# A change to a kernel

A Trainium2 kernel in raw Bass. Each change is traced through the code before it is run; then its result is given, and at the end why.

## The inputs

From the reference program:

~~~python
D_MODEL = 2048
BATCH = 1
SEQ = 256
DEPTH = 1
CHUNK = 64
Q_BLOCK = 128
SB_HEADS = 8
SB_HEAD_DIM = 128
D_SB = SB_HEADS * SB_HEAD_DIM
D_CONV = D_MODEL // 2
CONV_WIDTH = 31
D_FF = 4 * D_MODEL
EPS = 1e-6
IN_SPLITS = (D_SB, D_SB, D_SB, D_CONV, D_CONV, D_MODEL, D_MODEL)
D_IN = sum(IN_SPLITS)
MEM_LEN = 256
RMS_EPS = 1e-6
DN_HEAD_DIM = 128
DN_WIDTH = D_MODEL // 2
DN_HEADS = DN_WIDTH // DN_HEAD_DIM
DN_CONV = 4
DN_CHUNK = 64
RW_HEAD_DIM = 64
RW_WIDTH = D_MODEL - DN_WIDTH
RW_HEADS = RW_WIDTH // RW_HEAD_DIM
RW_DECAY_LORA = 64
RW_AAA_LORA = 64
RW_GATE_LORA = 128
RW_GN_EPS = 64e-5
DN_COLS = 4 * DN_WIDTH + 2 * DN_HEADS
RW_COLS = 3 * RW_WIDTH + RW_DECAY_LORA + RW_AAA_LORA + RW_GATE_LORA
IN_COLS = DN_COLS + RW_COLS
XA_HEADS = 4
XA_HEAD_DIM = 128
XA_WIDTH = XA_HEADS * XA_HEAD_DIM
FFN_HIDDEN = 4 * D_MODEL
_drawn_inputs = setup_inputs
def setup_inputs(seed=0):
    out = dict(first_inputs(seed))
    for name, value in second_inputs(seed + 1).items():
        if name != "x":
            out[name + "_2"] = value
    return out
def setup_inputs(seed=0):
    import zlib
    import numpy as np
    out = dict(_drawn_inputs(seed))
    spreads = {}
    factors = {'g_conv_ln': 3.865,
     'b_conv_ln': 4.654,
     'g_post_mix': 3.362,
     'g_pre_mlp': 3.772,
     'g_post_mlp': 4.06,
     'mix_norm_w_2': 4.854,
     'dn_norm_w_2': 64.0,
     'rw_w2_2': 64.0,
     'rw_a0_2': 5.393,
     'rw_a2_2': 5.964,
     'rw_k_k_2': 64.0,
     'rw_k_a_2': 8.0,
     'rw_ln_w_2': 175.908,
     'rw_ln_b_2': 200.0,
     'xa_norm_w_2': 42.911,
     'mem_norm_w_2': 43.053,
     'ffn_norm_w_2': 35.328,
     'final_norm_w_2': 21.082}
    for name, (base, spread) in spreads.items():
        noise = np.random.default_rng([zlib.crc32(name.encode()), seed]).standard_normal(out[name].shape)
        drawn = base * np.exp(spread * noise) if base else spread * noise
        out[name] = jnp.asarray(drawn.astype(out[name].dtype))
    for name, factor in factors.items():
        out[name] = (out[name] * factor).astype(out[name].dtype)
    return out
~~~

## The kernel

This version passes the check below. Parts that the changes do not touch are left out, as marked.

~~~python
from contextlib import ExitStack
import numpy as np
import concourse.bass as bass
from concourse import mybir
F32 = mybir.dt.float32
F32R = mybir.dt.float32r
ALU = mybir.AluOpType
ACT = mybir.ActivationFunctionType
AX = mybir.AxisListType
P = 128
T = 256
D = 2048
DT = D // P
EPS = 1e-6
PAD = 4
COLS = T + PAD
BW = 256
KG = 4
RING = 4
# ... lines 20 to 47 left out
    before = (i[:, None] < i[None, :]).astype(np.float32)
# ... lines 49 to 62 left out
class Gemm:
    def __init__(self, plan, name, w, k, n0, n, x, kind, dst, x_from=0, bias=None, k0=0, apart=P):
        self.name, self.w, self.n0, self.x, self.kind, self.dst = name, w, n0, x, kind, dst
        self.k0, self.x_from, self.bias, self.apart = k0, x_from, bias, apart
        self.groups = k // (P * KG)
        self.blocks = n // BW
        self.b0, self.s0, self.sum0, self.sq0 = plan.blocks, plan.slabs, plan.sums, plan.squares
        self.unroll = 4 if self.groups == 1 else 2
        self.turn = self.unroll * self.groups
        plan.blocks += self.blocks
        plan.slabs += self.blocks * self.groups
        plan.sums += self.blocks if kind != "store" else 0
        plan.squares += self.blocks if kind == "relu2" else 0
        plan.stages.append(self)
        assert self.s0 % RING == 0 and self.turn % RING == 0
    def slab(self, i, block, j):
        o = block * self.groups + j
        return o % RING, self.s0 // RING + i * (self.turn // RING) + o // RING, self.s0 + i * self.turn + o
class Steps:
    def __init__(self, sem, names):
        self.sem, self.names, self.n = sem, names, 0
    def at(self, name, r=0):
        return r * len(self.names) + self.names.index(name) + 1
    def done(self, ins, name, r=0):
        self.n += 1
        assert self.at(name, r) == self.n, (name, r, self.names[(self.n - 1) % len(self.names)])
        ins.then_inc(self.sem, 1)
    def wait(self, eng, name, r=0):
        eng.wait_ge(self.sem, self.at(name, r))
# ... lines 92 to 95 left out
def build_program(nc, a, out):
    plan = Plan()
    ctx = ExitStack()
    with ctx:
# ... lines 100 to 107 left out
        def sem(name):
            return ctx.enter_context(nc.semaphore(name))
# ... lines 110 to 112 left out
        half = at("half", [P, 2, T], F32)
        sq = at("sq", [P, 2, T], F32)
        rs = at("rs", [P, T], F32)
        sq_sum = at("sq_sum", [P, T], F32)
        resid = at("resid", [P, DT, T], F32)
        xa_at = top[0]
        xa = at("xa", [P, DT, 2 * T], F32R)
        xb_at = top[0]
        xb = at("xb", [P, DT, 2 * T], F32R)
        work_at = top[0]
        work = at("work", [P, 64, COLS], F32)
        cst = at("cst", [P, len(CONSTS), P], F32)
        vec = at("vec", [P, NV1 + NV2], F32)
        small = at("small", [P, 144], F32)
# ... lines 127 to 130 left out
        def const(name):
            return cst[:, CONSTS.index(name), :]
        def v1(name, i=0):
            return vec[:, V1[name] + i:V1[name] + i + 1]
        pg = ctx.enter_context(nc.psum_tensor("pg", [P, 2, 2, 2 * T], F32))
        p4 = ctx.enter_context(nc.psum_tensor("p4", [P, 4, 512], F32))
        ps = [p4[:, n] for n in range(4)]
# ... lines 138 to 140 left out
        g_qkv = Gemm(plan, "qkv", w_in, D, 0, 3072, xa, "store", (work, TQ, PAD), bias=V1["b_in"])
        g_gsb = Gemm(plan, "gate_sb", w_in, D, 5120, 2048, xa, "store", (work, TGS, PAD), bias=V1["b_in"] + 40)
        g_gcv = Gemm(plan, "gate_cv", w_in, D, 7168, 2048, xa, "store", (work, TGC, PAD), bias=V1["b_in"] + 56)
# ... lines 144 to 149 stand in the diff
            down = Gemm(plan, f"down{p}", a["w_down"], D, 0, D, xb, "add" if p else "store", (work, 16, PAD), k0=p * D)
            ff1 += [up, down]
        consts_in = sem("consts_in")
        resid_in = [sem(f"resid_in{n}") for n in range(4)]
        raw_in = [sem(f"raw_in{n}") for n in range(RING)]
        hi_ready = sem("hi_ready")
        lo_ready = sem("lo_ready")
        slab_used = sem("slab_used")
        half_out = sem("half_out")
        evacuated = sem("evacuated")
        summed = sem("summed")
        squared, rounded = sem("squared"), sem("rounded")
        x_ready = sem("x_ready")
        norm_sq, norm_used, norm_sum = sem("norm_sq"), sem("norm_used"), sem("norm_sum")
        norm_rs, norm_nx, norm_hi = sem("norm_rs"), sem("norm_nx"), sem("norm_hi")
        norm_res = sem("norm_res")
        dve_seq, act_seq = sem("dve_seq"), sem("act_seq")
        glu_sig, glu_u = sem("glu_sig"), sem("glu_u")
        att_z, att_zs, att_ln, att_sp, att_s, att_t = [sem("att_" + n) for n in ("z", "zs", "ln", "sp", "s", "t")]
        att_a, att_vt, att_o, att_hi, att_lo, att_vp = [sem("att_" + n) for n in ("a", "vt", "o", "hi", "lo", "vp")]
        conv_done, gates_done, merged_hi, merged = sem("conv_done"), sem("gates_done"), sem("merged_hi"), sem("merged")
        ln_sum, ln_mid, ln_sq, ln_var, ln_std = [sem("ln_" + n) for n in ("sum", "mid", "sq", "var", "std")]
# ... lines 172 to 177 stand in the diff
            ins.then_inc(dve_seq, 1)
            nc.vector.wait_ge(dve_seq, seq["dve"])
        def act_link(ins):
            seq["act"] += 1
            ins.then_inc(act_seq, 1)
            nc.scalar.wait_ge(act_seq, seq["act"])
        def run_blocks(eng, n, unroll, body, after=None, each=None):
# ... lines 185 to 198 left out
        def load_weights(sp, g):
            w = g.w.rearrange("(k p) n -> p k n", p=P)
            def block(i, v):
                first = sp.snap(g.n0 + (i * g.unroll + v) * BW) if not isinstance(i, int) else g.n0 + (i * g.unroll + v) * BW
                for j in range(g.groups):
                    slot, turn, s = g.slab(i, v, j)
                    k = g.k0 // P + j * KG
                    sp.wait_ge(lo_ready, s + 1)
                    sp.dma_start(raw[:, slot], w[:, k:k + KG, bass.ds(first, BW)]).then_inc(raw_in[slot], 16)
            run_blocks(sp, g.blocks, g.unroll, block)
        def split_hi(act, g, i, v, each=None):
            for j in range(g.groups):
# ... lines 211 to 213 left out
                nc.scalar.activation(hi[:, slot], raw[:, slot], ACT.Copy).then_inc(hi_ready, 1)
                if each:
                    each()
        def take_half(act, g, i, v):
            b = g.b0 + i * g.unroll + v
            par = (g.b0 + v) % 2
            act.wait_ge(slab_used, g.slab(i, v, g.groups - 1)[2] + 1 + RING)
            act.wait_ge(evacuated, b + 2)
            if g.bias is None:
                nc.scalar.activation(half[:, :, :], pg[:, par, :, T:2 * T], ACT.Copy).then_inc(half_out, 1)
            else:
                for t in range(2):
                    c = g.bias + 2 * (i * g.unroll + v) + t
                    ins = nc.scalar.activation(half[:, t], pg[:, par, t, T:2 * T], ACT.Identity,
                                               bias=vec[:, bass.ds(c, 1)])
                ins.then_inc(half_out, 1)
        def gemm_act(act, g, after=None, follows=None, each=None):
            def block(i, v):
                split_hi(act, g, i, v + 1, each)
                take_half(act, g, i, v)
            run_blocks(act, g.blocks - 1, g.unroll, block, after, each)
            if follows:
                split_hi(act, follows, 0, 0, each)
            n = g.blocks - 1
            take_half(act, g, n // g.unroll, n % g.unroll)
            if after:
                after(n)
        def split_lo(dve, g, i, v, each=None):
            for j in range(g.groups):
                slot, turn, s = g.slab(i, v, j)
                dve.wait_ge(hi_ready, s + 1)
                nc.vector.tensor_tensor(lo[:, slot], raw[:, slot], hi[:, slot].bitcast(F32),
                                        ALU.subtract).then_inc(lo_ready, 1)
                if each:
                    each()
        def evacuate(dve, g, i, v):
            t = i * g.unroll + v
            par = (g.b0 + v) % 2
            into, tile, off = g.dst
            dve.wait_ge(half_out, g.b0 + t + 1)
            psum = pg[:, par, :, 0:T]
            place = into[:, bass.ds(tile + 2 * t, 2), off:off + T]
            if g.kind == "store":
                nc.vector.tensor_tensor(place, psum, half[:, :, :], ALU.add).then_inc(evacuated, 1)
                return
            own = g.sum0 + t + 1
            if g.kind in ("add", "mult"):
                nc.vector.tensor_tensor(half[:, :, :], psum, half[:, :, :], ALU.add).then_inc(summed, 1)
                dve.wait_ge(summed, own)
# ... lines 263 to 268 stand in the diff
            nc.vector.scalar_tensor_tensor(out=sq[:, :, :], in0=sq[:, :, :], scalar=0.0, in1=sq[:, :, :],
                                           op0=ALU.max, op1=ALU.mult).then_inc(squared, 1)
            dve.wait_ge(squared, own_sq)
            nc.vector.tensor_copy(place, sq[:, :, :]).then_inc(rounded, 1)
            dve.wait_ge(rounded, own_sq)
            rest = into[:, bass.ds(tile + 2 * t, 2), T:2 * T]
            nc.vector.tensor_tensor(rest, sq[:, :, :], place.bitcast(F32), ALU.subtract).then_inc(evacuated, 1)
        def gemm_dve(dve, g, after=None, follows=None, each=None):
            def block(i, v):
                split_lo(dve, g, i, v + 1, each)
                evacuate(dve, g, i, v)
            run_blocks(dve, g.blocks - 1, g.unroll, block, after, each)
            if follows:
                split_lo(dve, follows, 0, 0, each)
            n = g.blocks - 1
            evacuate(dve, g, n // g.unroll, n % g.unroll)
            if after:
                after(n)
        def gemm_pe(pe, g, after=None, x_tiles=None, of=None, each=None):
            def block(i, v, waits=False):
                par = (g.b0 + v) % 2
# ... lines 290 to 296 stand in the diff
                        pe.wait_ge(x_ready, x_tiles + KG * (j + 1))
                    for t in range(2):
                        c = t * g.apart
                        for k in range(KG):
# ... lines 301 to 306 stand in the diff
                    ins.then_inc(slab_used, 1)
                    if each:
                        each()
            if x_tiles is not None or of:
                for v in range(g.unroll):
                    block(0, v, waits=(v == 0))
                    if after:
# ... lines 314 to 320 stand in the diff
            if n or k >= 2:
                act.wait_ge(norm_used, DT * n + k - 1)
            nc.scalar.activation(sq[:, k % 2], src[:, tile0 + k, off:off + T], ACT.Square).then_inc(norm_sq, 1)
        def norm_act(act, n, src, off, tile0, ready, k0=0):
            act_link(nc.scalar.activation(small[:, 140:141], const("ones")[:, 0:1], ACT.Ln))
            for k in range(k0, DT):
# ... lines 327 to 332 stand in the diff
            else:
                act.wait_ge(norm_used, DT * (n + 1))
            act_link(nc.scalar.activation(rs[:, :], ps[0][:, 0:T], ACT.Ln, scale=1.0 / D, bias=EPS))
            nc.scalar.activation(rs[:, :], rs[:, :], ACT.Exp, scale=-0.5).then_inc(norm_rs, 1)
        def squares_beside(act, g, n, src, off, tile0):
            def after(m):
                if m:
                    act.wait_ge(evacuated, g.b0 + m + 2)
# ... lines 341 to 349 stand in the diff
                    ins = nc.gpsimd.tensor_tensor(sq_sum[:, :], sq_sum[:, :], sq[:, k % 2], ALU.add)
                else:
                    if POOLED.index(n):
                        pool.wait_ge(norm_sum, POOLED.index(n))
                    ins = nc.gpsimd.tensor_copy(sq_sum[:, :], sq[:, 0])
                ins.then_inc(norm_used, 1)
        def norm_total(pe, n):
            pe.wait_ge(norm_used, DT * (n + 1))
            nc.tensor.matmul(ps[0][:, 0:T], lhsT=const("ones"), rhs=sq_sum[:, :], start=True, stop=True).then_inc(norm_sum, 1)
        def norm_split_act(act, m, x, tmp=half, k0=0, k1=DT):
            for k in range(k0, k1):
                act.wait_ge(norm_nx, DT * m + k + 1)
                nc.scalar.activation(x[:, k, 0:T], tmp[:, k % 2], ACT.Copy).then_inc(norm_hi, 1)
        def norm_pe(pe, n, k0=0, k1=DT):
            for k in range(k0, k1):
                pe.wait_ge(norm_sq, DT * n + k + 1)
                ins = nc.tensor.matmul(ps[0][:, 0:T], lhsT=const("ones"), rhs=sq[:, k % 2],
                                       start=(k == 0), stop=(k == DT - 1))
                ins.then_inc(norm_used, 1)
        def norm_rs_dve(dve, n):
            dve.wait_ge(norm_rs, n + 1)
        def norm_split_dve(dve, m, x, src, off, tile0, gain, x_tiles, tmp=half, k0=0, k1=DT):
            for k in range(k0, k1 + 1):
                if k < k1:
                    if k >= 2:
                        dve.wait_ge(x_ready, x_tiles + k - 1)
                    nc.vector.scalar_tensor_tensor(out=tmp[:, k % 2], in0=src[:, tile0 + k, off:off + T],
                                                   scalar=gain(k), in1=rs[:, :], op0=ALU.mult,
                                                   op1=ALU.mult).then_inc(norm_nx, 1)
                if k > k0:
                    dve.wait_ge(norm_hi, DT * m + k)
# ... lines 381 to 398 stand in the diff
        def conv(dve, lot):
            for c, j in lot:
                acc, x = work[:, TY + c, PAD:COLS], u[:, c, j:j + T]
# ... lines 402 to 415 left out
        def att_pe(pe, m):
# ... lines 417 to 427 left out
            if m % 2 == 0:
# ... lines 429 to 438 left out
                nc.tensor.transpose(ps[2][:, P:T], v[:, P:T], const("ident")).then_inc(att_vp, 1)
# ... lines 440 to 443 left out
                nc.tensor.matmul(ps[1][:, P:T], lhsT=const("ones"), rhs=la[:, T:3 * P], start=False,
                                 stop=True).then_inc(att_s, 1)
        def att_act(act, m):
            h = m // 2
            if m % 2 == 0 and h > 0:
                act.wait_ge(att_o, h)
                nc.scalar.activation(xb[:, h - 1, 0:T], ps[3][:, 0:T], ACT.Copy).then_inc(att_hi, 1)
            if h >= SB_H:
                return
            if m % 2 == 0:
# ... lines 454 to 456 left out
                nc.scalar.activation(vt[:, :, :], ps[2][:, 0:T].rearrange("p (a b) -> p a b", a=2),
                                     ACT.Copy).then_inc(att_vt, 1)
# ... lines 459 to 461 left out
                nc.scalar.activation(la[:, :], la[:, :], ACT.Ln, bias=1.0).then_inc(att_ln, 1)
            else:
                act.wait_ge(att_t, h + 1)
                nc.scalar.activation(la[:, :], zs[:, :], ACT.Exp).then_inc(att_a, 1)
        def att_dve(dve, m):
            h = m // 2
            if m % 2 == 0 and h > 0:
                dve.wait_ge(att_hi, h)
                nc.vector.tensor_tensor(xb[:, h - 1, T:2 * T], ps[3][:, 0:T], xb[:, h - 1, 0:T].bitcast(F32),
                                        ALU.subtract).then_inc(att_lo, 1)
# ... lines 472 to 481 left out
                nc.vector.tensor_tensor(diag(la), diag(la), both("before"), ALU.mult).then_inc(att_sp, 1)
# ... lines 483 to 493 left out
                    ins = nc.tensor.matmul(ps[0][:, 0:T], lhsT=const("ones"), rhs=work[:, TY + c, PAD:COLS],
                                           start=(c == 0), stop=(c == 7))
# ... lines 496 to 499 left out
                    ins = nc.tensor.matmul(ps[1][:, 0:T], lhsT=const("ones"), rhs=work[:, 16 + c, PAD:COLS],
                                           start=(c == 0), stop=(c == 7))
                ins.then_inc(ln_var, 1)
        def ln_act(act, m):
# ... lines 504 to 506 left out
            if m == 2:
                act.wait_ge(ln_var, 1)
                act_link(nc.scalar.activation(rs[:, :], ps[1][:, 0:T], ACT.Ln, scale=1.0 / CV, bias=EPS))
                nc.scalar.activation(rs[:, :], rs[:, :], ACT.Exp, scale=-0.5).then_inc(ln_std, 1)
            if m == 3:
                act.wait_ge(ln_y, 1)
                for c in range(8):
                    ins = nc.scalar.activation(work[:, 16 + c, PAD:COLS], work[:, TY + c, PAD:COLS], ACT.Sigmoid,
                                               scale=v1("g_conv_ln", c), bias=v1("b_conv_ln", c))
                ins.then_inc(ln_sig, 1)
            if m == 5:
                act.wait_ge(ln_f, 1)
                nc.scalar.activation(xb[:, 8:16, 0:T], conv_y, ACT.Copy).then_inc(ln_hi, 1)
        def ln_dve(dve, m):
            if m == 0:
                dve.wait_ge(ln_sum, 1)
                nc.vector.scalar_tensor_tensor(out=conv_y, in0=ps[0][:, None, 0:T].to_broadcast([P, 8, T]),
                                               scalar=-1.0 / CV, in1=conv_y, op0=ALU.mult,
                                               op1=ALU.add).then_inc(ln_mid, 1)
# ... lines 526 to 536 left out
            if m == 6:
                dve.wait_ge(ln_hi, 1)
                nc.vector.tensor_tensor(xb[:, 8:16, T:2 * T], conv_y, xb[:, 8:16, 0:T].bitcast(F32),
                                        ALU.subtract).then_inc(x_ready, 16)
# ... lines 541 to 543 left out
        def merge_act(act, m):
            if m >= 0:
                act.wait_ge(merged, m + 1)
                nc.scalar.activation(pair(xa, m), pair(gates(TGS), m), ACT.Copy).then_inc(merged_hi, 1)
        def merge_dve(dve, m):
            if m >= 1:
                dve.wait_ge(merged_hi, m)
                nc.vector.tensor_tensor(pair(xa, m - 1, T, 2 * T), pair(gates(TGS), m - 1),
                                        pair(xa, m - 1).bitcast(F32), ALU.subtract).then_inc(x_ready, 2)
            if m < 8:
                dve.wait_ge(evacuated, g_cvo.b0 + m + 3)
                nc.vector.tensor_tensor(pair(gates(TGS), m), pair(gates(TGS), m), pair(gates(TGC), m),
                                        ALU.add).then_inc(merged, 1)
        def blocks_out(eng, g):
            eng.wait_ge(evacuated, g.b0 + g.blocks + 2)
        def v2(name, i=0):
            c = NV1 + V2[name] + i
            return vec[:, c:c + 1]
        w2in = a["w_in_2"]
        DQ, DK, DV, DZ, RR, RK, RV, RL, RG, GA, GB = 0, 8, 16, 24, 32, 40, 48, 56, 57, 58, 59
        g_dn = Gemm(plan, "dn", w2in, D, 0, 4096, xa, "store", (work, DQ, PAD))
# ... lines 565 to 572 stand in the diff
        ff2 = []
        for p in range(FF_PIECES):
            ff2 += [Gemm(plan, f"w1_{p}", a["ffn_w1_2"], D, p * D, D, xa, "relu2", (xb, 0, 0)),
                    Gemm(plan, f"w2_{p}", a["ffn_w2_2"], D, 0, D, xb, "add", (resid, 0, 0), k0=p * D)]
        def over(name, shape, region, byte):
            start = {"xa": xa_at, "xb": xb_at, "work": work_at}[region]
            return at(name, shape, F32, start + byte)
# ... lines 580 to 613 left out
        rw_mat = {n: over("rw_" + n, [P, 8, P], "xa", 16384 + 4096 * i) for i, n in enumerate(("ba", "ka", "br", "kr"))}
        rw_lw = over("rw_lw", [P, 1024], "xa", 16384)
        rw_g2 = over("rw_g2", [P, 1024], "xa", 20480)
# ... lines 617 to 623 stand in the diff
        xm = small[:, 120:136]
        inv_pe = [x + s_ for l in range(LEVELS) for x in ([f"t{l}", f"u{l}"] if l else ["t0"]) for s_ in "ab"]
        inv_dve = ["m0a", "m0b", "m1a", "u0a", "m1b", "u0b"]
# ... lines 627 to 758 left out
        def l2_pe(pe, m):
            h = m - 9
            if 0 <= h < DN_H:
                L2.act.wait(pe, "sq", h)
                if h >= 2:
                    L2.act.wait(pe, "root", h - 2)
                L2.pe.done(nc.tensor.matmul(ps[h % 2], lhsT=const("ones"), rhs=sq[:, :, :].rearrange("p a b -> p (a b)"),
                                            start=True, stop=True), "sum", h)
# ... lines 767 to 1024 left out
        def step_of(gen):
            return lambda: next(gen, None)
        def rest_of(gen):
            for _ in gen:
                pass
# ... lines 1030 to 1096 left out
        def rwp_act(act):
# ... lines 1098 to 1112 left out
            for j in range(8):
                ins = nc.scalar.activation(rw_d[:, j], rw_a[:, j], ACT.Identity, scale=v2("rw_k_a_2", j),
                                           bias=omka[:, j:j + 1])
# ... lines 1116 to 1137 left out
                ins = nc.vector.tensor_tensor_scan(rw_c[:, c, 4:132], const("ones"), rw_c[:, c, 4:132], 0.0, ALU.mult,
                                                   ALU.add)
# ... lines 1140 to 1153 left out
            RP.dve.done(nc.vector.tensor_tensor(rw_kk[:, :, :], rw_kk[:, :, :], rw_root, ALU.mult), "kk")
# ... lines 1155 to 1200 left out
        def rw_pe(pe, r):
# ... lines 1202 to 1213 left out
            place = lambda hh: (2 * r + hh // 2, 64 * (hh % 2))
# ... lines 1215 to 1271 left out
        def rw_act(act, r):
# ... lines 1273 to 1281 left out
            for c in range(2):
# ... lines 1283 to 1288 left out
                if not c:
                    RW.pe.wait(act, "st", r)
                    for j in range(2):
                        ins = nc.scalar.activation(rw_st[:, j], st_bank[:, 64 * j:64 * j + 64], ACT.Copy,
                                                   scale=fac[:, 2 * r + j:2 * r + j + 1])
# ... lines 1294 to 1321 left out
        RN = Trio("rwn", ["mean", "var", "gate"], ["mid", "y1", "y3", "y4", "lo"], ["sq", "ln", "root", "hi"])
        def rwn_pe(pe):
# ... lines 1324 to 1326 left out
            RN.act.wait(pe, "sq")
            RN.pe.done(eight("ones_head", rw_d), "var")
            yield
            RN.act.wait(pe, "ln")
            pe.wait_ge(lora_in, 16 * 3)
            for j in range(8):
                ins = nc.tensor.matmul(all4[:, j], lhsT=rw_g2[:, j * P:(j + 1) * P], rhs=work[:, RG, PAD:COLS], start=True,
# ... lines 1334 to 1343 stand in the diff
            yield
            RN.pe.wait(act, "var")
            RN.act.done(nc.scalar.activation(rw_a[:, :, :], all4, ACT.Ln, scale=1.0 / RW_D, bias=64e-5), "ln")
            RN.act.wait(act, "ln")
            RN.act.done(nc.scalar.activation(rw_a[:, :, :], rw_a[:, :, :], ACT.Exp, scale=-0.5), "root")
# ... lines 1349 to 1365 stand in the diff
                                                       op1=ALU.add), "mid")
            yield
            yield
            RN.act.wait(dve, "root")
# ... lines 1370 to 1374 left out
            RN.dve.wait(dve, "y1")
            RN.dve.done(nc.vector.tensor_tensor(rw_r, rw_r, rw_bn[:, :, :], ALU.add), "y3")
            RN.dve.wait(dve, "y3")
            RN.pe.wait(dve, "gate")
            RN.dve.done(nc.vector.tensor_tensor(rw_r, rw_r, all4, ALU.mult), "y4")
            yield
# ... lines 1381 to 1392 stand in the diff
            blocks_out(pe, g_xq)
            for h in range(XA_H):
                for m in range(2):
# ... lines 1396 to 1441 left out
        def _(sp):
            for n in range(4):
                sp.dma_start(resid[:, 4 * n:4 * n + 4], a["x"][:, 4 * n:4 * n + 4]).then_inc(resid_in[n], 16)
# ... lines 1445 to 1452 left out
            sp.wait_ge(out_done, 64)
        @block.gpsimd
        def _(pool):
# ... lines 1456 to 1472 stand in the diff
            norm_act(act, 0, resid, 0, 0, lambda e, k: e.wait_ge(resid_in[k // 4], 16))
            split_hi(act, g_glu, 0, 0)
            norm_split_act(act, 0, xa)
# ... lines 1476 to 1482 left out
            blocks_out(act, g_gcv)
            nc.scalar.activation(gates(TGS), gates(TGS), ACT.Sigmoid).then_inc(gates_done, 1)
            nc.scalar.activation(gates(TGC), gates(TGC), ACT.Sigmoid).then_inc(gates_done, 1)
# ... lines 1486 to 1494 stand in the diff
            norm_act(act, 3, work, PAD, 16, lambda e, k: blocks_out(e, ff1[-1]), DT - 2)
            norm_act(act, 4, resid, 0, 0, lambda e, k: e.wait_ge(norm_res, DT + k + 1))
            norm_split_act(act, 2, xa)
# ... lines 1498 to 1504 left out
            rwp_first_act(act)
            rest_of(core)
            rwp_act(act)
# ... lines 1508 to 1528 stand in the diff
            dve.sem_inc(slab_used, RING)
            dve.sem_inc(evacuated, 2)
            dve_link(nc.vector.memset(u[:, :, 0:UPAD], 0.0))
# ... lines 1532 to 1543 left out
            gemm_dve(dve, g_gsb, beside, follows=g_gcv)
            gemm_dve(dve, g_gcv, lambda m: beside(m + 8), follows=g_sbo)
            att_dve(dve, 16)
            dve.wait_ge(gates_done, 2)
# ... lines 1548 to 1562 stand in the diff
            gemm_dve(dve, g_dn, conv_l2, follows=g_gab)
            gemm_dve(dve, g_gab, lambda m: conv_l2(16), follows=g_rw)
            core = dn_core(dve, gates_dve, dn_dve, dnf_dve)
            dve_link(nc.vector.tensor_scalar(omka, vec[:, NV1 + V2["rw_k_a_2"]:NV1 + V2["rw_k_a_2"] + 8], -1.0, 1.0,
                                             ALU.mult, ALU.add))
            gemm_dve(dve, g_rw, lambda m: shift_dve(dve, m), follows=g_oa, each=step_of(core))
            rest_of(core)
            rwp_dve(dve)
# ... lines 1571 to 1591 stand in the diff
        @block.tensor
        def _(pe):
            pe.wait_ge(consts_in, 32)
# ... lines 1595 to 1599 left out
            att_pe(pe, 16)
            pe.wait_ge(att_lo, SB_H)
            gemm_pe(pe, g_sbo, lambda m: ln_pe(pe, m))
# ... lines 1603 to 1616 stand in the diff
            rest_of(core)
            rwp_pe(pe)
            RP.dve.wait(pe, "t3")
            RP.act.wait(pe, "t2")
            for r in range(4):
                rw_pe(pe, r)
            DF.dve.wait(pe, "lo")
# ... lines 1624 to 1644 stand in the diff
    from concourse import mybir as _mybir
    from concourse.bass_utils import run_bass_kernel_spmd as _run
    def tiles(x):
# ... lines 1648 to 1657 left out
    }
    for name in ("w_in", "w_sb_out", "w_conv_out", "w_o", "w_up", "w_down", "w_in_2", "w_out_2", "xa_wq_2", "xa_wk_2",
                 "xa_wv_2", "xa_wo_2", "ffn_w1_2", "ffn_w2_2", "rw_w2_2", "rw_a2_2", "rw_g2_2"):
# ... lines 1661 to 1666 stand in the diff
    return _np.ascontiguousarray(r.results[0]["out"].T).reshape(1, T, D)
~~~

## The check

Each version is built for the chip and then run in the instruction-level simulator with its race detector on. The run must end, and the outputs must be finite and agree with the reference within bounds. A version can fail by a data race, a semaphore race, a deadlock, NaN or inf, wrong values, a read of memory that it has not written, or a refusal by the build. The simulator fills memory that was never written with NaN and refuses most reads of bytes that still belong to an earlier tile.

## Change 1, to the kernel above

~~~diff
--- before.py
+++ after.py
@@ -144,6 +144,8 @@
         g_sbo = Gemm(plan, "sb_out", a["w_sb_out"], D // 2, 0, D, xb, "mult", (work, TGS, PAD))
         g_cvo = Gemm(plan, "conv_out", a["w_conv_out"], D // 2, 0, D, xb, "mult", (work, TGC, PAD), x_from=8)
         g_wo = Gemm(plan, "w_o", a["w_o"], D, 0, D, xa, "store", (work, 16, PAD))
+        g_mk = Gemm(plan, "mem_k", a["xa_wk_2"], D, 0, 512, xb, "scaled", (work, 0, PAD))
+        g_mv = Gemm(plan, "mem_v", a["xa_wv_2"], D, 0, 512, xb, "scaled", (work, 4, PAD))
         ff1 = []
         for p in range(FF_PIECES):
             up = Gemm(plan, f"up{p}", a["w_up"], D, p * D, D, xa, "relu2", (xb, 0, 0))
@@ -172,6 +174,9 @@
         ln_y, ln_sig, ln_f, ln_hi = [sem("ln_" + n) for n in ("y", "sig", "f", "hi")]
         out_ready, out_done = sem("out_ready"), sem("out_done")
         masks_in, mem_in = sem("masks_in"), sem("mem_in")
+        mem_sq, mem_sum, mem_rs, mem_hi, kv_out, kv_in = [sem(n) for n in ("mem_sq", "mem_sum", "mem_rs", "mem_hi",
+                                                                           "kv_out", "kv_in")]
+        MEM, MEM_SQ, MEM_SUM, MEM_RS, ADD_TMP = 32, 48, 50, 51, 52
         seq = {"dve": 0, "act": 0}
         def dve_link(ins):
             seq["dve"] += 1
@@ -263,6 +268,13 @@
                 nc.vector.tensor_tensor(place, place, half[:, :, :],
                                         ALU.add if g.kind == "add" else ALU.mult).then_inc(evacuated, 1)
                 return
+            if g.kind == "scaled":
+                nc.vector.tensor_tensor(half[:, :, :], psum, half[:, :, :], ALU.add).then_inc(summed, 1)
+                dve.wait_ge(summed, own)
+                dve.wait_ge(mem_rs, 1)
+                nc.vector.tensor_tensor(place, half[:, :, :], work[:, MEM_RS, None, PAD:COLS].to_broadcast([P, 2, T]),
+                                        ALU.mult).then_inc(evacuated, 1)
+                return
             own_sq = g.sq0 + t + 1
             nc.vector.tensor_tensor(sq[:, :, :], psum, half[:, :, :], ALU.add).then_inc(summed, 1)
             dve.wait_ge(summed, own)
@@ -290,7 +302,7 @@
                 pe.wait_ge(evacuated, g.b0 + i * g.unroll + v + 1)
                 for j in range(g.groups):
                     slot, turn, s = g.slab(i, v, j)
-                    pe.wait_ge(lo_ready, s + 1 + RING)
+                    pe.wait_ge(hi_ready, s + 1)
                     if waits and of:
                         pe.wait_ge(evacuated, of.b0 + KG // 2 * (j + 1) + 2)
                     elif waits:
@@ -301,6 +313,11 @@
                             kk = g.x_from + j * KG + k
                             nc.tensor.matmul(pg[:, par, t, :], lhsT=hi[:, slot, k, c:c + P], rhs=g.x[:, kk, :],
                                              start=(j == 0 and k == 0), stop=False)
+                    pe.wait_ge(lo_ready, s + 1 + RING)
+                    for t in range(2):
+                        c = t * g.apart
+                        for k in range(KG):
+                            kk = g.x_from + j * KG + k
                             ins = nc.tensor.matmul(pg[:, par, t, 0:T], lhsT=lo[:, slot, k, c:c + P],
                                                    rhs=g.x[:, kk, 0:T], start=False,
                                                    stop=(j == g.groups - 1 and k == KG - 1))
@@ -314,7 +331,7 @@
                         after(v)
                 rest = g.blocks - g.unroll
                 run_blocks(pe, rest, g.unroll, lambda i, v: block(i + 1, v),
-                           (lambda t: after(t + g.unroll)) if after else None)
+                           (lambda t: after(t + g.unroll)) if after else None, each)
             else:
                 run_blocks(pe, g.blocks, g.unroll, block, after, each)
         def square_tile(act, n, k, src, off, tile0):
@@ -327,6 +344,15 @@
                 ready(act, k)
                 square_tile(act, n, k, src, off, tile0)
             norm_root(act, n)
+        def norm_act_steps(act, n, src, off, tile0, ready):
+            act_link(nc.scalar.activation(small[:, 140:141], const("ones")[:, 0:1], ACT.Ln))
+            for k in range(DT):
+                ready(act, k)
+                square_tile(act, n, k, src, off, tile0)
+                if k % 2:
+                    yield
+            norm_root(act, n)
+            yield
         def norm_root(act, n):
             if n in POOLED:
                 act.wait_ge(norm_sum, POOLED.index(n) + 1)
@@ -341,9 +367,46 @@
                     for k in (2 * m - 2, 2 * m - 1):
                         square_tile(act, n, k, src, off, tile0)
             return after
-        POOLED = (1, 3, 6, 7, 8)
-        def norm_pool(pool, n):
+        POOLED = (1, 3, 5, 6, 7)
+        def mem_pool(pool, k):
+            if not k:
+                pool.wait_ge(mem_in, 16)
+            square = work[:, MEM_SQ + k % 2, PAD:COLS]
+            if k >= 2:
+                pool.wait_ge(mem_sum, k - 1)
+            nc.gpsimd.tensor_tensor(square, work[:, MEM + k, PAD:COLS], work[:, MEM + k, PAD:COLS], ALU.mult).then_inc(mem_sq, 1)
+            pool.wait_ge(mem_sq, k + 1)
+            total = work[:, MEM_SUM, PAD:COLS]
+            if k:
+                pool.wait_ge(mem_sum, k)
+                ins = nc.gpsimd.tensor_tensor(total, total, square, ALU.add)
+            else:
+                ins = nc.gpsimd.tensor_copy(total, square)
+            ins.then_inc(mem_sum, 1)
+        def mem_act(act, k):
+            if not k:
+                act.wait_ge(mem_in, 16)
+                blocks_out(act, g_cvo)
+            nc.scalar.activation(xb[:, k, 0:T], work[:, MEM + k, PAD:COLS], ACT.Copy,
+                                 scale=v2("mem_norm_w_2", k)).then_inc(mem_hi, 1)
+        def mem_dve(dve, k):
+            dve.wait_ge(mem_hi, k + 1)
+            nc.vector.scalar_tensor_tensor(out=xb[:, k, T:2 * T], in0=work[:, MEM + k, PAD:COLS], scalar=v2("mem_norm_w_2", k),
+                                           in1=xb[:, k, 0:T].bitcast(F32), op0=ALU.mult,
+                                           op1=ALU.subtract).then_inc(x_ready, 1)
+        def mem_root_act(act):
+            rs_mem = work[:, MEM_RS, PAD:COLS]
+            act.wait_ge(mem_sum, DT + 1)
+            act_link(nc.scalar.activation(rs_mem, ps[1][:, 0:T], ACT.Ln, scale=1.0 / D, bias=EPS))
+            nc.scalar.activation(rs_mem, rs_mem, ACT.Exp, scale=-0.5).then_inc(mem_rs, 1)
+        def mem_total(pe):
+            pe.wait_ge(mem_sum, DT)
+            nc.tensor.matmul(ps[1][:, 0:T], lhsT=const("ones"), rhs=work[:, MEM_SUM, PAD:COLS], start=True,
+                             stop=True).then_inc(mem_sum, 1)
+        def norm_pool(pool, n, each=None):
             for k in range(DT):
+                if each:
+                    each(k)
                 pool.wait_ge(norm_sq, DT * n + k + 1)
                 if k:
                     pool.wait_ge(norm_used, DT * n + k)
@@ -381,18 +444,22 @@
                     nc.vector.tensor_tensor(x[:, k - 1, T:2 * T], tmp[:, (k - 1) % 2],
                                             x[:, k - 1, 0:T].bitcast(F32), ALU.subtract).then_inc(x_ready, 1)
         def norm_add_dve(dve, n, added, tile0, gain):
+            rest_of(norm_add_steps(dve, n, added, tile0, gain))
+        def norm_add_steps(dve, n, added, tile0, gain, tmp=half):
             norm_rs_dve(dve, n)
             for k in range(DT + 1):
+                if k and k % 2 == 0:
+                    yield
                 if k < DT:
                     if k >= 2:
                         dve.wait_ge(norm_res, DT * added + k - 1)
                     seq["dve"] += 1
-                    nc.vector.scalar_tensor_tensor(out=half[:, k % 2], in0=work[:, tile0 + k, PAD:COLS],
+                    nc.vector.scalar_tensor_tensor(out=tmp[:, k % 2], in0=work[:, tile0 + k, PAD:COLS],
                                                    scalar=gain(k), in1=rs[:, :], op0=ALU.mult,
                                                    op1=ALU.mult).then_inc(dve_seq, 1)
                 if k:
                     dve.wait_ge(dve_seq, seq["dve"] - (1 if k < DT else 0))
-                    nc.vector.tensor_tensor(resid[:, k - 1], resid[:, k - 1], half[:, (k - 1) % 2],
+                    nc.vector.tensor_tensor(resid[:, k - 1], resid[:, k - 1], tmp[:, (k - 1) % 2],
                                             ALU.add).then_inc(norm_res, 1)
         glu = lambda t: work[:, t:t + 8, PAD:COLS]
         conv_steps = [(c, j) for c in range(8) for j in range(CONV)]
@@ -565,8 +632,6 @@
         g_gab = Gemm(plan, "gab", w2in, D, 4096, BW, xa, "store", (work, GA, PAD), apart=DN_H)
         g_rw = Gemm(plan, "rw", w2in, D, 4112, 3328, xa, "store", (work, RR, PAD))
         g_oa = Gemm(plan, "w_out dn", a["w_out_2"], D // 2, 0, D, xb, "add", (resid, 0, 0))
-        g_mk = Gemm(plan, "mem_k", a["xa_wk_2"], D, 0, 512, xa, "store", (work, 0, PAD))
-        g_mv = Gemm(plan, "mem_v", a["xa_wv_2"], D, 0, 512, xa, "store", (work, 4, PAD))
         g_ob = Gemm(plan, "w_out rw", a["w_out_2"], D // 2, 0, D, xb, "add", (resid, 0, 0), x_from=8, k0=D // 2)
         g_xq = Gemm(plan, "xa_q", a["xa_wq_2"], D, 0, 512, xa, "store", (work, 8, PAD))
         g_xo = Gemm(plan, "xa_o", a["xa_wo_2"], 512, 0, D, xb, "add", (resid, 0, 0))
@@ -617,7 +682,6 @@
         rw_bn = over("rw_bn", [P, 8, T], "xb", 16384)
         rw_d = over("rw_d", [P, 8, T], "xb", 16384 + 8192)
         rw_tt = over("rw_tt", [P, 8, HALF], "xb", 16384 + 8192)
-        mem = over("mem", [P, DT, T], "work", 16 * COLS * 4)
         xs = over("xs", [P, 8, T], "work", 16 * COLS * 4)
         xp = over("xp", [P, 8, T], "work", 16 * COLS * 4 + 8192)
         xv = over("xv", [P, 4, 2, P], "work", 16 * COLS * 4 + 16384)
@@ -1334,10 +1398,6 @@
                                        stop=True)
             RN.pe.done(ins, "gate")
             yield
-            RN.dve.wait(pe, "y4")
-            for n in range(4):
-                norm_pe(pe, 5, 4 * n, 4 * n + 4)
-                yield
         def rwn_act(act):
             RN.dve.wait(act, "mid")
             RN.act.done(nc.scalar.activation(rw_d[:, :, :], rw_r, ACT.Square), "sq")
@@ -1349,17 +1409,6 @@
             yield
             RN.dve.wait(act, "y4")
             RN.act.done(nc.scalar.activation(xb[:, 8:16, 0:T], rw_r, ACT.Copy), "hi")
-            yield
-            act.wait_ge(mem_in, 16)
-            for n in range(4):
-                for k in range(4 * n, 4 * n + 4):
-                    square_tile(act, 5, k, mem, 0, 0)
-                if n == 3:
-                    norm_root(act, 5)
-                yield
-            for n in range(8):
-                norm_split_act(act, 3, xa, sq, 2 * n, 2 * n + 2)
-                yield
         def rwn_dve(dve):
             RN.pe.wait(dve, "mean")
             RN.dve.done(nc.vector.scalar_tensor_tensor(out=rw_r, in0=all4, scalar=-1.0 / RW_D, in1=rw_r, op0=ALU.mult,
@@ -1381,12 +1430,6 @@
             RN.act.wait(dve, "hi")
             RN.dve.done(nc.vector.tensor_tensor(xb[:, 8:16, T:2 * T], rw_r, xb[:, 8:16, 0:T].bitcast(F32), ALU.subtract),
                         "lo")
-            for n in range(4):
-                yield
-            norm_rs_dve(dve, 5)
-            for n in range(8):
-                norm_split_dve(dve, 3, xa, mem, 0, 0, lambda k: v2("mem_norm_w_2", k), 80, sq, 2 * n, 2 * n + 2)
-                yield
         XA_ = Trio("xat", ["s", "v", "p", "o"], ["max", "sub", "sum", "div", "p", "lo"], ["v", "exp", "hi"])
         xs4 = xs[:, :, :].rearrange("p (h m) k -> p h m k", m=2)
         def xat_pe(pe):
@@ -1456,17 +1499,21 @@
             pool.wait_ge(x_ready, 48)
             pool.dma_start(masks[:, :, :], a["masks"]).then_inc(masks_in, 16)
             pool.dma_start(al, a["dn_ab"]).then_inc(masks_in, 16)
-            norm_pool(pool, 1)
+            pool.dma_start(work[:, MEM:MEM + DT, PAD:COLS], a["mem"]).then_inc(mem_in, 16)
+            norm_pool(pool, 1, lambda k: mem_pool(pool, k))
+            blocks_out(pool, g_mv)
+            pool.dma_start(a["kv"], work[:, 0:8, PAD:COLS]).then_inc(kv_out, 16)
             norm_pool(pool, 3)
             blocks_out(pool, g_rw)
             pool.dma_start(rw_lw[0:64, :], a["rw_w2_2"]).then_inc(lora_in, 16)
             pool.dma_start(rw_lw[64:P, :], a["rw_a2_2"]).then_inc(lora_in, 16)
             RW.dve.wait(pool, "y", 3)
             pool.dma_start(rw_g2[:, :], a["rw_g2_2"]).then_inc(lora_in, 16)
-            pool.dma_start(mem[:, :, :], a["mem"]).then_inc(mem_in, 16)
+            pool.wait_ge(kv_out, 16)
+            pool.dma_start(work[:, 0:8, PAD:COLS], a["kv"]).then_inc(kv_in, 16)
+            norm_pool(pool, 5)
             norm_pool(pool, 6)
             norm_pool(pool, 7)
-            norm_pool(pool, 8)
         @block.scalar
         def _(act):
             act.wait_ge(consts_in, 32)
@@ -1486,9 +1533,24 @@
             gemm_act(act, g_sbo, lambda m: ln_act(act, m), follows=g_cvo)
             gemm_act(act, g_cvo, lambda m: merge_act(act, m - 1), follows=g_wo)
             merge_act(act, 7)
-            gemm_act(act, g_wo, squares_beside(act, g_wo, 1, work, PAD, 16), follows=ff1[0])
-            norm_act(act, 1, work, PAD, 16, lambda e, k: blocks_out(e, g_wo), DT - 2)
-            norm_act(act, 2, resid, 0, 0, lambda e, k: e.wait_ge(norm_res, k + 1))
+            squares = squares_beside(act, g_wo, 1, work, PAD, 16)
+            def mem_beside(m):
+                squares(m)
+                if 2 <= m < 6:
+                    for k in range(4 * (m - 2), 4 * (m - 1)):
+                        mem_act(act, k)
+            gemm_act(act, g_wo, mem_beside, follows=g_mk)
+            def post_mix():
+                norm_act(act, 1, work, PAD, 16, lambda e, k: blocks_out(e, g_wo), DT - 2)
+                mem_root_act(act)
+                yield
+                yield
+                yield
+                yield from norm_act_steps(act, 2, resid, 0, 0, lambda e, k: e.wait_ge(norm_res, k + 1))
+            norms = post_mix()
+            gemm_act(act, g_mk, follows=g_mv, each=step_of(norms))
+            gemm_act(act, g_mv, follows=ff1[0], each=step_of(norms))
+            rest_of(norms)
             norm_split_act(act, 1, xa)
             for g, n in zip(ff1, ff1[1:] + [g_dn]):
                 gemm_act(act, g, squares_beside(act, g, 3, work, PAD, 16) if g is ff1[-1] else None, follows=n)
@@ -1508,21 +1570,19 @@
             for r in range(4):
                 rw_act(act, r)
             tail = rwn_act(act)
-            gemm_act(act, g_oa, follows=g_mk, each=step_of(tail))
+            gemm_act(act, g_oa, follows=g_ob, each=step_of(tail))
             rest_of(tail)
-            gemm_act(act, g_mk, follows=g_mv)
-            gemm_act(act, g_mv, follows=g_ob)
-            gemm_act(act, g_ob, squares_beside(act, g_ob, 6, resid, 0, 0), follows=g_xq)
-            norm_act(act, 6, resid, 0, 0, lambda e, k: blocks_out(e, g_ob), DT - 2)
-            norm_split_act(act, 4, xa)
+            gemm_act(act, g_ob, squares_beside(act, g_ob, 5, resid, 0, 0), follows=g_xq)
+            norm_act(act, 5, resid, 0, 0, lambda e, k: blocks_out(e, g_ob), DT - 2)
+            norm_split_act(act, 3, xa)
             gemm_act(act, g_xq, follows=g_xo)
             xat_act(act)
-            gemm_act(act, g_xo, squares_beside(act, g_xo, 7, resid, 0, 0), follows=ff2[0])
-            norm_act(act, 7, resid, 0, 0, lambda e, k: blocks_out(e, g_xo), DT - 2)
-            norm_split_act(act, 5, xa)
+            gemm_act(act, g_xo, squares_beside(act, g_xo, 6, resid, 0, 0), follows=ff2[0])
+            norm_act(act, 6, resid, 0, 0, lambda e, k: blocks_out(e, g_xo), DT - 2)
+            norm_split_act(act, 4, xa)
             for g, n in zip(ff2, ff2[1:] + [None]):
-                gemm_act(act, g, squares_beside(act, g, 8, resid, 0, 0) if g is ff2[-1] else None, follows=n)
-            norm_act(act, 8, resid, 0, 0, lambda e, k: blocks_out(e, ff2[-1]), DT - 2)
+                gemm_act(act, g, squares_beside(act, g, 7, resid, 0, 0) if g is ff2[-1] else None, follows=n)
+            norm_act(act, 7, resid, 0, 0, lambda e, k: blocks_out(e, ff2[-1]), DT - 2)
         @block.vector
         def _(dve):
             dve.sem_inc(lo_ready, RING)
@@ -1548,15 +1608,28 @@
             gemm_dve(dve, g_sbo, lambda m: ln_dve(dve, m), follows=g_cvo)
             gemm_dve(dve, g_cvo, lambda m: merge_dve(dve, m), follows=g_wo)
             merge_dve(dve, 8)
-            gemm_dve(dve, g_wo, follows=ff1[0])
-            norm_add_dve(dve, 1, 0, 16, lambda k: v1("g_post_mix", k))
+            def mem_beside(m):
+                if 2 <= m < 6:
+                    for k in range(4 * (m - 2), 4 * (m - 1)):
+                        mem_dve(dve, k)
+            gemm_dve(dve, g_wo, mem_beside, follows=g_mk)
+            def post_mix():
+                yield
+                yield
+                yield from norm_add_steps(dve, 1, 0, 16, lambda k: v1("g_post_mix", k), work[:, ADD_TMP:ADD_TMP + 2, PAD:COLS])
+            norms = post_mix()
+            gemm_dve(dve, g_mk, follows=g_mv, each=step_of(norms))
+            gemm_dve(dve, g_mv, follows=ff1[0], each=step_of(norms))
+            rest_of(norms)
+            blocks_out(dve, g_mv)
             norm_rs_dve(dve, 2)
-            norm_split_dve(dve, 1, xa, resid, 0, 0, lambda k: v1("g_pre_mlp", k), 48)
+            norm_split_dve(dve, 1, xa, resid, 0, 0, lambda k: v1("g_pre_mlp", k), 64)
             for g, n in zip(ff1, ff1[1:] + [g_dn]):
                 gemm_dve(dve, g, follows=n)
             norm_add_dve(dve, 3, 1, 16, lambda k: v1("g_post_mlp", k))
             norm_rs_dve(dve, 4)
-            norm_split_dve(dve, 2, xa, resid, 0, 0, lambda k: v2("mix_norm_w_2", k), 64)
+            norm_split_dve(dve, 2, xa, resid, 0, 0, lambda k: v2("mix_norm_w_2", k), 80)
+            dve.wait_ge(kv_out, 16)
             def conv_l2(m):
                 dn_conv_dve(dve, m)
                 l2_dve(dve, m)
@@ -1571,21 +1644,19 @@
             for r in range(4):
                 rw_dve(dve, r)
             tail = rwn_dve(dve)
-            gemm_dve(dve, g_oa, follows=g_mk, each=step_of(tail))
+            gemm_dve(dve, g_oa, follows=g_ob, each=step_of(tail))
             rest_of(tail)
-            gemm_dve(dve, g_mk, follows=g_mv)
-            gemm_dve(dve, g_mv, follows=g_ob)
             gemm_dve(dve, g_ob, follows=g_xq)
-            norm_rs_dve(dve, 6)
-            norm_split_dve(dve, 4, xa, resid, 0, 0, lambda k: v2("xa_norm_w_2", k), 96)
+            norm_rs_dve(dve, 5)
+            norm_split_dve(dve, 3, xa, resid, 0, 0, lambda k: v2("xa_norm_w_2", k), 96)
             gemm_dve(dve, g_xq, follows=g_xo)
             xat_dve(dve)
             gemm_dve(dve, g_xo, follows=ff2[0])
-            norm_rs_dve(dve, 7)
-            norm_split_dve(dve, 5, xa, resid, 0, 0, lambda k: v2("ffn_norm_w_2", k), 112)
+            norm_rs_dve(dve, 6)
+            norm_split_dve(dve, 4, xa, resid, 0, 0, lambda k: v2("ffn_norm_w_2", k), 112)
             for g, n in zip(ff2, ff2[1:] + [None]):
                 gemm_dve(dve, g, follows=n)
-            norm_rs_dve(dve, 8)
+            norm_rs_dve(dve, 7)
             for k in range(DT):
                 nc.vector.scalar_tensor_tensor(out=work[:, k, PAD:COLS], in0=resid[:, k], scalar=v2("final_norm_w_2", k),
                                                in1=rs[:, :], op0=ALU.mult, op1=ALU.mult).then_inc(out_ready, 1)
@@ -1603,14 +1674,26 @@
             pe.wait_ge(x_ready, 32)
             gemm_pe(pe, g_cvo)
             gemm_pe(pe, g_wo, x_tiles=32)
-            norm_total(pe, 1)
-            norm_pe(pe, 2)
-            gemm_pe(pe, ff1[0], x_tiles=48)
+            def post_mix():
+                yield
+                norm_total(pe, 1)
+                mem_total(pe)
+                yield
+                yield
+                yield
+                for k in range(0, DT, 2):
+                    norm_pe(pe, 2, k, k + 2)
+                    yield
+            norms = post_mix()
+            gemm_pe(pe, g_mk, x_tiles=48, each=step_of(norms))
+            gemm_pe(pe, g_mv, each=step_of(norms))
+            rest_of(norms)
+            gemm_pe(pe, ff1[0], x_tiles=64)
             for n, g in enumerate(ff1[1:]):
                 gemm_pe(pe, g, of=None if n % 2 else ff1[n])
             norm_total(pe, 3)
             norm_pe(pe, 4)
-            gemm_pe(pe, g_dn, lambda m: l2_pe(pe, m), x_tiles=64)
+            gemm_pe(pe, g_dn, lambda m: l2_pe(pe, m), x_tiles=80)
             gemm_pe(pe, g_gab, lambda m: l2_pe(pe, 16))
             core = dn_core(pe, gates_pe, dn_pe, dnf_pe)
             gemm_pe(pe, g_rw, each=step_of(core))
@@ -1624,21 +1707,19 @@
             tail = rwn_pe(pe)
             gemm_pe(pe, g_oa, each=step_of(tail))
             rest_of(tail)
-            gemm_pe(pe, g_mk, x_tiles=80)
-            gemm_pe(pe, g_mv)
             RN.dve.wait(pe, "lo")
             gemm_pe(pe, g_ob)
-            norm_total(pe, 6)
+            norm_total(pe, 5)
             gemm_pe(pe, g_xq, x_tiles=96)
-            blocks_out(pe, g_mv)
+            pe.wait_ge(kv_in, 16)
             xat_pe(pe)
             XA_.dve.wait(pe, "lo")
             gemm_pe(pe, g_xo)
-            norm_total(pe, 7)
+            norm_total(pe, 6)
             gemm_pe(pe, ff2[0], x_tiles=112)
             for n, g in enumerate(ff2[1:]):
                 gemm_pe(pe, g, of=None if n % 2 else ff2[n])
-            norm_total(pe, 8)
+            norm_total(pe, 7)
 def kernel(**inputs):
     import numpy as _np
     import concourse.bacc as _bacc
@@ -1661,6 +1742,7 @@
         arrays[name] = _np.asarray(inputs[name])[0]
     arrays = {k: _np.ascontiguousarray(v) for k, v in arrays.items()}
     aps = {k: nc.dram_tensor(k, v.shape, _mybir.dt.from_np(v.dtype), kind="ExternalInput").ap() for k, v in arrays.items()}
+    aps["kv"] = nc.dram_tensor("kv", (P, 8, T), F32, kind="Internal").ap()
     out = nc.dram_tensor("out", (D, T), F32, kind="ExternalOutput").ap()
     build_program(nc, aps, out)
     r = _run(nc, [arrays], core_ids=[0])
~~~

### Trace

1. Hunks in order.
- `g_mk`, `g_mv` are planned after `g_wo`, x=`xb`, kind "scaled", into `work` tiles 0..3 and 4..7.
- Six semaphores; `work` tiles 32..47 (MEM), 48/49, 50, 51, 52/53 get roles.
- `evacuate` gains "scaled", using `half`, `summed`, `mem_rs`.
- `gemm_pe` waits `hi_ready`, does the hi products, then waits `lo_ready` and does lo; `each` is passed on.
- `norm_act_steps` is added. POOLED is renumbered. `mem_pool`, `mem_act`, `mem_dve`, `mem_root_act`, `mem_total` are added. `norm_pool` takes `each`; `norm_add_steps` takes `tmp`.
- Old plan entries, the `mem` overlay and the memory norm in the rwn tail are removed.
- The Pool queue loads mem early, spills K/V to DRAM `kv`, reloads later.
- ACT, DVE and PE streams interleave the post-mix norms with `g_mk`/`g_mv`; norm and x_tiles numbers shift; `kv` is declared.

2. PE split. Is `hi_ready >= s+1` slab s? `split_lo` uses the same threshold before reading `hi`, so yes. `lo_ready` starts at RING, so `s + 1 + RING` is slab s's lo. `start` goes to the first hi matmul of each t, and `pg[:, par, t, :]` is 2T = 512 fp32, one bank per t. The lo products come later with start=False onto columns 0:T, whose bits are set. The `slab_used` increment still hangs on the last lo matmul. Sound.

3. Plan numbers. Two blocks each leave `b0` parity alone; 8 slabs each keep `s0 % 4 == 0`. "scaled" is not "store", so `plan.sums` counts it and `own` matches one `summed` increment per block. `plan.squares` is unaffected.

4. x_ready. The merges end at 48. `mem_dve` adds 16, giving 64. `g_mk` waits 52, 56, 60, 64. ff1[0] and split 1 use 64 (to 80), split 2 and `g_dn` 80 (to 96), split 3 and `g_xq` 96, split 4 and ff2 112. Each base equals the running count. `norm_hi`/`norm_nx` indices 0..4 have no hole. Norms 0..7 have no hole either, and POOLED indices 0..4 match the `norm_sum` increments.

5. Mem load. Pool issues it after `x_ready` 48, which comes with the last merge subtraction, so the gates are dead. Does anything live sit in tiles 32..53 until `g_dn`? `g_wo` and the downs write 16..31; `g_rw` writes 32..57 much later. The overlay for `masks` is left out, but it must outlive `g_rw`'s writes to 32..57, so it cannot lie there up to tile 53.

6. `mem_pool`. k=0: square in tile 48, `mem_sq` 1, copy to 50, `mem_sum` 1. k=2: waits `mem_sum` 1, so slot 0 was read. k=15: waits `mem_sum` 14 then 15, ends at 16. Each same-queue dependency has a semaphore. `mem_total` waits 16 and raises it to 17, which `mem_root_act` awaits. Only Pool increments before 16.

7. `xb` reuse. `mem_act` 0 waits `blocks_out(act, g_cvo)`, so both users of `xb` have finished. `mem_dve` k waits `mem_hi` k+1. DVE's `after(m)` for m=2..5 needs ACT's `after(m)`, which needs `evacuated` only up to block m-1, besides `norm_used` and `mem_in`. No cycle.

8. Post-mix interleaving. ACT and DVE call c follow slab c+3; PE call c follows slab c-1. ACT call 1 does squares 14, 15 and waits `norm_sum` 1. PE call 2, after slab 1, supplies it; slabs 0..3 were split by `follows`, so PE gets there. ACT then writes MEM_RS in the same call. DVE call 3 waits `norm_rs` 2: given. DVE evacuates `g_mk` block 0 after call 4 with `mem_rs` already 1.
 ACT call c from 4 squares k=2c-8, 2c-7, needing `norm_res` 2c-6. DVE call 3 gives 1, call 4 gives 3, call c gives 2c-5. It also needs `norm_used` 32+2c-8, which PE call c (k=2c-10, 2c-9) gives. PE slab c-1 needs hi slab c-1, split before ACT call c. At c=9, slab 8 needs block 0 evacuated, done after call 4. At c=11 ACT needs `norm_res` 16, and DVE call 11 does k=16. Call 12: `norm_root(2)` waits `norm_used` 48, PE call 12 after slab 11. No cycle.

9. Can ACT rewrite `rs` while DVE reads it? Root 2 follows the wait for `norm_res` 16, hence every multiply with `rs`. `ps[0]` is read by root 1 before `norm_sq` 33 releases PE's restart. `ps[1]` is another bank.

10. `norm_add_steps` temporaries are tiles 52/53, not `half`, so `evacuate` keeps `half`. `dve_seq` waits use the emission count, and no `dve_link` falls between steps. Rewriting a temporary waits `norm_res` k-1. The later call with `half` runs alone.

11. Values. The weight scales rows of mem before the product, and the root per token (a column) multiplies afterwards; rmsnorm commutes so. The hi part is rounded to F32R and lo is product minus hi. Broadcast on a middle None axis is the form `ln_dve` uses.

12. Before split 1 DVE waits `blocks_out(dve, g_mv)`, freeing `half` and `xb`; the up GEMM's writes to `xb` follow.

13. Spill. Pool waits `blocks_out(pool, g_mv)`; tiles 0..7 are unwritten through ff1, and DVE waits `kv_out` 16 before `g_dn`'s first evacuation. The reload waits `kv_out`, so DRAM is ordered, at full count 16 as the Trainium skill requires of a DMA semaphore.

14. Reload into tiles 0..7 after `RW.dve` "y" 3. This now happens beside the rwn tail; formerly `g_mk` wrote those tiles only after `rest_of(tail)`. Does rwn use an overlay there? `rw_bn`, `rw_d` are in `xb`, `rw_g2` in `xa`, `rw_r` presumably in tiles RR onwards. `rw_a`'s place is left out; it was not in tiles 16..31, where mem used to arrive at this same moment. It may lie in `xa`'s free first half or in tiles 0..15; the printed lines do not decide, and no guess counts as a finding. `g_xq` writes 8..15, disjoint. PE waits `kv_in` before `xat_pe`.

15. Removed waits. PE's `blocks_out(pe, g_mv)` is replaced by `kv_in`. `g_oa` now leads to `g_ob` in plan and streams alike; PE keeps `RN.dve.wait(pe, "lo")`. Norm 5's first square waits `norm_used` 79, within norm 4's 80.

16. Weighing: no printed line yields a fault. The riskiest new access is the K/V reload into tiles 0..7, whose only guard against earlier users is `RW.dve.wait(pool, "y", 3)`; the interleaved norms close by the counts in step 8. The forecast is a pass, with a data race at the reload as the alternative.

Verdict before the run: it passes the check (chance of passing: 72 in 100).

### Result

The version passed the check. It also gave the right result on a Trainium2 chip.

## Why change 1 passed

A near version failed with a data race:

~~~text
RaceCondition: Single-core race (core 0)
WRITE(work_59) without proper synchronization with prior op READ(work_59) that updates kv_out to 16, but this WRITE only waited on kv_out >= 0. The prior op is SDMA packets on SWDGE queue 0 (qPoolDynamic) engines 0,1,2,3,4,5,6,7,8,9,10,11,12,13,14,15 (#3 on engine 0).
Prior Instruction I-2393 :  PL DMACopy wait:S[evacuated]>=66 out=[dt.float32@kv_set:[[256, 1024], [1, 1], [1, 256]]] in=[dt.float32@work_59_set+4:[[16640, 128], [260, 8], [1, 256]]] queue=qPoolDynamic mode=Copy oob_is_err=True cce_op=AluOpType.bypass single_packet=False ant_dge_precooked=False  update:S[kv_out]+=16
[cut]
~~~

From that version to this one:

~~~diff
--- before.py
+++ after.py
@@ -1630,4 +1630,5 @@
             norm_rs_dve(dve, 4)
             norm_split_dve(dve, 2, xa, resid, 0, 0, lambda k: v2("mix_norm_w_2", k), 80)
+            dve.wait_ge(kv_out, 16)
             def conv_l2(m):
                 dn_conv_dve(dve, m)
~~~

The easiest place to break is the spill of K and V. `pool.dma_start(a["kv"], work[:, 0:8, PAD:COLS]).then_inc(kv_out, 16)` reads `work` tiles 0 to 7. `g_dn` then stores 4096 columns, 32 tiles, from `DQ` = 0 into the same place.

ff1 leaves those tiles alone: "up" writes `xb` and "down" writes from tile 16. No printed wait other than one on `kv_out` shows DVE that the DMA has finished reading. The Pool queue going on to `norm_pool(pool, 3)` shows issue, not completion. The Trainium skill's page "DMA: Bandwidth & Descriptors" counts a DMA as landed only at the full 16.

`dve.wait_ge(kv_out, 16)` stands before `gemm_dve(dve, g_dn, ...)` and closes this. The near version differs by that one line. Its message names the spill I-2393, which waits for `evacuated` >= 66, and a WRITE of `work_59` that had waited only for `kv_out >= 0`. The writer is not printed; it is likely the first `g_dn` store in `evacuate`. The deciding rule is the checker's, from the message: an engine's write over a DMA's source must be synchronized with that DMA's completion, here by a wait on `kv_out`.

The interleaved norms hold by count: ACT call c needs `norm_res` 2c-6, and DVE call c has given 2c-5, or 16 at call 11.

The trace in hindsight. The forecast was right. Step 13 decided it, citing the DVE wait for `kv_out` 16 before the first `g_dn` evacuation, the line the near version lacks.

Step 16 is false in "whose only guard against earlier users": `blocks_out(pool, g_rw)` also precedes the reload on Pool and covers the `g_dn` stores to tiles 0 to 7. Step 14 is false in "`g_xq` writes 8..15": its 512 columns are 4 tiles, 8 to 11, which are still disjoint from the reload. The counts of steps 4, 6 and 8 recompute correctly.

Step 14 rested on left-out lines and a guess ("`rw_r` presumably"), and step 5 inferred where `masks` can lie. The checker's pass settles both for the race detector; the chip run shows only a right result. Step 16 ranked the reload as riskiest, while the only failure a run shows is at the spill.

To carry over. When a change spills an SBUF region by DMA and a later GEMM stores to the same tiles, look for what synchronizes the writing engine with the spill's completion before the first store, such as its own wait on the spill's semaphore at its full count, or a wait for another engine that has waited for it; later issues on the DMA's queue do not show completion.
